# A change to a kernel

A Trainium2 kernel in raw Bass. Each change is traced through the code before it is run; then its result is given, and at the end why.

## The inputs

From the reference program:

~~~python
D_MODEL = 2048
BATCH = 1
SEQ = 256
DEPTH = 1
A_HEADS = 16
A_KV_HEADS = 4
A_HEAD_DIM = 64
A_GROUP = A_HEADS // A_KV_HEADS
WINDOW = 128
A_BLOCK = 128
A_Q_WIDTH = A_HEADS * A_HEAD_DIM
A_KV_WIDTH = A_KV_HEADS * A_HEAD_DIM
N_BUCKETS = 32
MAX_DISTANCE = 128
B_HEADS = 4
B_KEY_DIM = 128
B_VAL_DIM = 256
B_QK_WIDTH = B_HEADS * B_KEY_DIM
B_V_WIDTH = B_HEADS * B_VAL_DIM
B_GATE_RANK = 16
B_GATE_TAU = 16.0
B_CHUNK = 64
D_FF = -(-(8 * D_MODEL) // (3 * 256)) * 256
EPS = 1e-6
NEG_INF = -1e30
IN_SPLITS = (A_Q_WIDTH, A_KV_WIDTH, A_KV_WIDTH,
             B_QK_WIDTH, B_QK_WIDTH, B_V_WIDTH, B_GATE_RANK, B_V_WIDTH,
             D_MODEL, D_MODEL)
IN_WIDTH = sum(IN_SPLITS)
CHUNK = 64
Q_BLOCK = 128
CONV_WIDTH = 1024
CONV_K = 3
MLA_HEADS = 16
Q_LORA = 512
KV_LORA = 512
QK_NOPE = 128
QK_ROPE = 64
V_HEAD = 128
MLA_WIDTH = MLA_HEADS * V_HEAD
ROPE_THETA = 10000.0
MEM_TOKENS = 256
MEM_HEADS = 4
MEM_HEAD_DIM = 256
MEM_WIDTH = MEM_HEADS * MEM_HEAD_DIM
def setup_inputs(seed=0):
    out = dict(first_inputs(seed))
    for name, value in second_inputs(seed + 1).items():
        if name != "x":
            out[name + "_2"] = value
    return out
def setup_inputs(seed=0):
    import zlib
    import numpy as np
    out = dict(_drawn_inputs(seed))
    spreads = {}
    factors = {'norm_mix_g': 3.198,
     'sinks': 20.586,
     'b_gate': 3.283,
     'gla_norm_g': 7.158,
     'norm_ffn_g': 3.615,
     'norm_g_2': 4.453,
     'mla_q_norm_g_2': 39.067,
     'mla_kv_norm_g_2': 45.684,
     'mla_qn_nope_g_2': 40.134,
     'mla_qn_rope_g_2': 56.894,
     'mla_kn_nope_g_2': 42.416,
     'mla_kn_rope_g_2': 60.505,
     'mem_norm_g_2': 36.856,
     'mem_qn_g_2': 38.818,
     'mem_kn_g_2': 44.351}
    for name, (base, spread) in spreads.items():
        noise = np.random.default_rng([zlib.crc32(name.encode()), seed]).standard_normal(out[name].shape)
        drawn = base * np.exp(spread * noise) if base else spread * noise
        out[name] = __import__('jax').numpy.asarray(drawn.astype(out[name].dtype))
    for name, factor in factors.items():
        out[name] = (out[name] * factor).astype(out[name].dtype)
    return out
~~~

## The kernel

This version passes the check below. Parts that the changes do not touch are left out, as marked.

~~~python
from contextlib import ExitStack, contextmanager
import numpy as np
import concourse.bass as bass
from concourse import mybir
ALU = mybir.AluOpType
ACT = mybir.ActivationFunctionType
AX = mybir.AxisListType
F32 = mybir.dt.float32
F32R = mybir.dt.float32r
I32 = mybir.dt.int32
P = 128
S = 256
# ... lines 13 to 15 left out
CW = 512
NEG = -1e30
EPS = 1e-6
AH, AKV, AD = 16, 4, 64
AG = AH // AKV
BH, BK, BV = 4, 128, 256
RANK = 16
TAU = 16.0
FF = 5632
FT = FF // P
# ... lines 26 to 35 left out
MH, DN, DR, DV = 16, 128, 64, 128
# ... lines 37 to 57 left out
CQ_HEAD = 10
# ... lines 59 to 71 left out
    at, cols, o = {}, [], 0
    for name, a in parts.items():
        a = np.asarray(a, np.float32)
        at[name] = (o, a.shape[1])
# ... lines 76 to 89 left out
class Count:
    def __init__(self):
        self.n, self.i, self.stride = 0, None, 0
    def at(self, k=0):
        v = self.n + k
        return v if self.i is None else v + self.i * self.stride
    def next(self, by=1):
        self.n += by
        return self.at()
    def rounds(self, size, k=0):
        v = (self.n + k) // size
        return v if self.i is None else v + self.i * (self.stride // size)
    def slot(self, size, k=0):
        assert self.stride % size == 0
        return (self.n + k) % size
@contextmanager
def engine_loop(eng, n, counts):
    starts = {c: c.n for c in counts}
    with eng.Fori(0, n) as i:
        for c, by in counts.items():
            c.i, c.stride = i, by
        yield i
        for c, by in counts.items():
            assert c.n - starts[c] == by, (c.n - starts[c], by)
    for c, by in counts.items():
        c.i, c.stride, c.n = None, 0, starts[c] + n * by
def need(eng, sem, value):
    if isinstance(value, int) and value <= 0:
        return
    eng.wait_ge(sem, value)
# ... lines 120 to 123 left out
        self.grans = kts // per
def segments():
# ... lines 126 to 156 left out
    mla = []
# ... lines 158 to 170 left out
GATED = {"ob": "silu", "gate_a": "sigmoid", "ge": "sigmoid", "mz": "silu", "gc": "sigmoid", "gm": "sigmoid"}
# ... lines 172 to 176 left out
def build(nc, ap, out, scratch):
    SEG = segments()
    ALL = [(c, k) for _, n, cs in SEG for k in range(n) for c in cs]
    with ExitStack() as ctx:
        def sb(name, shape, dt=F32):
            return ctx.enter_context(nc.sbuf_tensor(name, shape, dt))
        def sem(name):
            return ctx.enter_context(nc.semaphore(name))
# ... lines 185 to 193 left out
        etmp = sb("etmp", [P, T, CW])
# ... lines 195 to 212 left out
        va = area(28, 2).rearrange("p (t n) -> p t n", t=T)
# ... lines 214 to 239 left out
        cgt = area(0, 4).rearrange("p (t n) -> p t n", t=T)
# ... lines 241 to 250 left out
        qs = area(0, 3).rearrange("p (t n) -> p t n", t=T)
# ... lines 252 to 262 left out
        acc = [ctx.enter_context(nc.psum_tensor(f"acc{i}", [P, T, 512], F32)) for i in range(2)]
        bankt = ctx.enter_context(nc.psum_tensor("banks", [P, 4, 512], F32))
# ... lines 265 to 271 stand in the diff
        astep = sem("astep")
        x_in, c_in, g_in, small_in = sem("x_in"), sem("c_in"), sem("g_in"), sem("small_in")
        b_in, b_row, b_ready = sem("b_in"), sem("b_row"), sem("b_ready")
        gla_in, mem_in, fin_in = sem("gla_in"), sem("mem_in"), sem("fin_in")
        x_split = sem("x_split")
        stored = sem("stored")
        out_ready = sem("out_ready")
# ... lines 279 to 285 left out
        def _(sp):
            sp.dma_start(xres[:], ap["x"].rearrange("(t p) n -> p t n", p=P)).then_inc(x_in, 16)
            G = Count()
# ... lines 289 to 324 left out
        def _(pe):
            G, C, U, XS = Count(), Count(), Count(), Count()
            mm = pe.matmul
            def granule(c, g, bank, first_k=0, last_k=None):
                pe.wait_ge(lo_done, G.at(1))
# ... lines 330 to 342 left out
                last.then_inc(w_used, 1)
                G.n += 1
            def low_rank(c):
                pe.wait_ge(lo_done, G.at(1))
                s = G.slot(SPL)
                hi = w_hi[:, s, 0:KT * RANK].rearrange("p (k n) -> p k n", k=KT)
                lo = w_lo[:, s, 0:KT * RANK].rearrange("p (k n) -> p k n", k=KT)
                o = acc[C.slot(2)][0:RANK, 0, 0:S]
                for kt in range(KT):
                    mm(o, hi[:, kt, :], XH["A"][:, kt, :], start=(kt == 0), stop=False)
                    mm(o, lo[:, kt, :], XH["A"][:, kt, :], start=False, stop=False)
                    last = mm(o, hi[:, kt, :], XL["A"][:, kt, :], start=False, stop=(kt == KT - 1))
# ... lines 355 to 361 stand in the diff
                pe.wait_ge(unit_src, U.at(2))
                need(pe, unit_free, U.at(-2))
                ko = [bankt[:, U.slot(4, t), 0:DR] for t in range(T)]
                pe.wait_ge(lo_done, G.at(2))
                ks = G.slot(SPL, 1)
# ... lines 367 to 391 left out
                last, _ = both(head, head.grans - 1, 0, 0)
                last.then_inc(w_used, 1)
                G.n += 1
                pe.wait_ge(lo_done, G.at(2))
                last, end = both(rest, 0, KT, CQ_HEAD)
                last.then_inc(w_used, 2)
                end.then_inc(unit_done, T)
                G.n += 2
                U.n += T
                for g in range(1, rest.grans):
# ... lines 402 to 408 stand in the diff
                    return
                for g in range(c.grans):
                    granule(c, g, C.slot(2))
                C.n += 1
            def run(name):
                n, chunks = next((n, cc) for nm, n, cc in SEG if nm == name)
# ... lines 415 to 424 left out
            def background(*chunks):
                for c in chunks:
                    if isinstance(c, str):
                        c = next(x for x in singles if x.name == c)
                    behind.extend((c, g) for g in range(c.grans))
            behind = []
# ... lines 431 to 437 stand in the diff
                        granule(c, g, C.slot(2))
                    if g == c.grans - 1:
# ... lines 440 to 471 left out
            def turn_quarter(v):
# ... lines 473 to 479 stand in the diff
                    if g == 2:
# ... lines 481 to 483 left out
            def product_and_turn(name, total, into):
# ... lines 485 to 596 left out
            with engine_loop(pe, (n - 1) // 2, {G: 32, C: 4, U: 4}):
                for _ in range(2):
                    chunk(chunks[0])
                    for _ in range(2):
                        unit(turn_pair)
# ... lines 602 to 608 stand in the diff
                for k in range(4):
                    if k == 0:
                        XS.n += 1
                        pe.wait_ge(x_split, XS.at(0))
                    for half in range(2):
                        pe.wait_ge(lo_done, G.at(1))
                        s = G.slot(SPL)
# ... lines 616 to 626 left out
                        last.then_inc(w_used, 1)
# ... lines 628 to 689 left out
            run("mem_out")
            def find(name):
# ... lines 692 to 698 stand in the diff
                        unit(turn_pair)
                        if more:
# ... lines 701 to 837 left out
            def slot(self, k=0):
                return stage[:, self.U.slot(4, k), :]
        @block.scalar
        def _(act):
            act.dma_start(cst[:], ap["const"]).then_inc(c_in, 16)
            o = 0
            for nm, rows in GAINS:
                act.dma_start(grow[o:o + rows, :], ap[nm].rearrange("(r p) -> r p", p=P)).then_inc(g_in, 16)
# ... lines 846 to 856 left out
            def split(n):
                s, r = W.G.slot(SPL), W.G.slot(RAW)
                act.wait_ge(landed[r], (W.G.rounds(RAW) + 1) * 16)
# ... lines 860 to 863 left out
            def split_unit(dst, kt, gain=None):
# ... lines 865 to 869 left out
                else:
                    for k in range(2):
                        ins = act.activation(XH[dst][:, kt + k, :], b[:, k * S:(k + 1) * S], ACT.Copy,
                                             scale=gcol[:, gain + k:gain + k + 1])
# ... lines 874 to 876 left out
            def norm_split(dst, kt0, kts, gain, back=()):
                for p in range(kts // 2 + 2):
                    if back and p < kts // 2:
                        W.back(back[p])
                    if p >= 2:
                        split_unit(dst, kt0 + 2 * (p - 2), None if gain is None else gain + 2 * (p - 2))
            def product_and_turn(dst, gain=None):
                for k in range(4):
                    plain()
                    W.some(1)
                    for p in range(2):
# ... lines 888 to 893 stand in the diff
                if half is None:
                    ins = act.activation(dst, acc[W.C.slot(2)][:], ACT.Tanh, scale=0.5)
                else:
                    for t in range(T):
# ... lines 898 to 905 stand in the diff
                    done_chunk()
# ... lines 907 to 915 stand in the diff
                    w, o = width(h)
                    act.activation(work[:, o:o + w], work[:, o:o + w], ACT.Exp, bias=sm[:, 16 + h:17 + h],
# ... lines 918 to 926 stand in the diff
            W.split_next()
# ... lines 928 to 959 left out
            act.dma_start(w_up17[0:RANK, :], ap["w_gate_up"]).then_inc(gla_in, 16)
            act.dma_start(w_up17[RANK:RANK + 1, :], ap["b_gate"].rearrange("(a n) -> a n", a=1)).then_inc(gla_in, 16)
# ... lines 962 to 967 left out
            for t in range(T):
                act.wait_ge(act_req, W.R.at(1))
                act.activation(gtmp[:, t, :], gtmp[:, t, :], ACT.Exp, scale=-1.0).then_inc(astep, 1)
# ... lines 971 to 974 left out
            for t in range(T):
# ... lines 976 to 979 left out
                act.activation(gtmp[:, 1, :], W.bank(), ACT.Exp, scale=-1.0).then_inc(act_done, 1)
# ... lines 981 to 1007 left out
            def ffn_pass(units=2):
                W.split_next()
                evac_tanh(None, r_half)
                W.more()
                done_chunk()
                skip_units(units)
# ... lines 1014 to 1020 stand in the diff
            ffn_pass()
            ffn_pass()
            skip_units(2)
            def down_pass(q, i, last=False):
# ... lines 1025 to 1032 left out
                for _ in range(8):
# ... lines 1034 to 1036 left out
            with engine_loop(act, (FT // 4 - 3) // 2, {W.G: 16, W.R: 2}) as i:
                down_pass(0, i * 8 + 8)
# ... lines 1039 to 1044 stand in the diff
            done_chunk()
            W.split_next()
            skip_units(2)
            done_chunk()
# ... lines 1049 to 1077 left out
                    W.R.next()
                    skip_units(1)
# ... lines 1080 to 1085 stand in the diff
                split_unit("B", 8 + 2 * p, GCOL["mla_q_norm_g_2"] + 2 * p)
            plain()
# ... lines 1088 to 1091 left out
            for h in range(2):
                plain()
                if h == 1:
                    W.more()
                    conv_split(0)
# ... lines 1097 to 1108 stand in the diff
                    places.append(side2)
                ks = MLA_BACK[pr % 2]
# ... lines 1111 to 1137 left out
        def _(dve):
            W = Walk(dve)
            V = Count()
            XS = Count()
            SRC, REQ = Count(), Count()
            def split(n):
                s, r = W.G.slot(SPL), W.G.slot(RAW)
                dve.wait_ge(hi_done, W.G.at(1))
# ... lines 1146 to 1148 left out
            def tell(sem_):
                dve.sem_inc(sem_, 1)
            def this():
                return ALL[W.next - 2][0]
            TT, TS, STT, CP = dve.tensor_tensor, dve.tensor_scalar, dve.scalar_tensor_tensor, dve.tensor_copy
# ... lines 1154 to 1156 left out
            def rsqrt(n, dim):
                ms, y, q = sm[:, 0:n], sm[:, n:2 * n], sm[:, 96:96 + n]
                TS(ms, ms, 1.0 / dim, EPS, ALU.mult, ALU.add).then_inc(step, 1)
                dve.wait_ge(step, V.next())
                TS(y.bitcast(I32), ms.bitcast(I32), -0.5, 1597463007.0, ALU.mult, ALU.add).then_inc(step, 1)
                dve.wait_ge(step, V.next())
                for _ in range(3):
                    TT(q, y, y, ALU.mult).then_inc(step, 1)
                    dve.wait_ge(step, V.next())
                    STT(q, q, -0.5, ms, ALU.mult, ALU.mult).then_inc(step, 1)
                    dve.wait_ge(step, V.next())
                    STT(y, q, 1.5, y, ALU.add, ALU.mult).then_inc(step, 1)
                    dve.wait_ge(step, V.next())
            def row_rstd(x, w):
                nq = w // CW
                for t in range(T):
                    for q in range(nq):
                        v = x[:, t, q * CW:(q + 1) * CW]
                        ttr(etmp[:, q % 2, :], v, v, sm[:, 4 + t * nq + q:5 + t * nq + q]).then_inc(step, 1)
# ... lines 1176 to 1178 left out
                dve.tensor_reduce(sm[:, 0:2], sm[:, 4:4 + T * nq].rearrange("p (t q) -> p t q", t=T), AX.X, ALU.add).then_inc(step, 1)
# ... lines 1180 to 1187 left out
            def row_end():
                dve.tensor_reduce(sm[:, 0:2], sm[:, 4:12].rearrange("p (t q) -> p t q", t=T), AX.X, ALU.add).then_inc(step, 1)
# ... lines 1190 to 1222 left out
            def norm_split(dst, kt0, kts, gain, x, w, back=(), scaled=False, meanwhile=None):
                if not scaled:
                    row_rstd(x, w)
                def fill(p, s):
# ... lines 1227 to 1229 left out
                    TS(s[:, 1, :], x[:, 1, p * 256:(p + 1) * 256], sm[:, 3:4], None, ALU.mult).then_inc(unit_src, 1)
# ... lines 1231 to 1250 left out
            def ask_tanh(c):
                dve.wait_ge(w_used, W.E.next(c.grans))
                a = acc[W.C.slot(2)]
                W.C.next()
                dve.sem_inc(act_req, 1)
                REQ.n += 1
                dve.wait_ge(act_done, W.R.next())
                return a
            def take_copy(dst, w=CW):
                W.split_next()
# ... lines 1261 to 1272 stand in the diff
                    W.split_next()
# ... lines 1274 to 1295 stand in the diff
                W.split_next()
# ... lines 1297 to 1306 stand in the diff
                if c.name in GATED:
# ... lines 1308 to 1333 stand in the diff
            dve.wait_ge(unit_done, W.U.at(1))
            CP(gcol[:], W.bank()[:, 0:NG]).then_inc(unit_free, 1)
# ... lines 1336 to 1347 left out
            CP(posf, posi[:]).then_inc(step, 1)
            dve.wait_ge(step, V.next())
            for t in range(T):
                TS(ang[:, t * 32:(t + 1) * 32], con("inv_freq"), posf[:, t:t + 1], None, ALU.mult).then_inc(step, 1)
                dve.wait_ge(step, V.next())
            csv = cs[:]
            for k, (shift, add) in enumerate(((0.0, 0.0), (0.25, TWO_PI / 4))):
                TS(turns, ang, 1.0 / TWO_PI, shift, ALU.mult, ALU.add).then_inc(step, 1)
                dve.wait_ge(step, V.next())
                TS(turns, turns, 12582912.0, -12582912.0, ALU.add, ALU.add).then_inc(step, 1)
                dve.wait_ge(step, V.next())
                STT(tmp, turns, -c1, ang, ALU.mult, ALU.add).then_inc(step, 1)
                dve.wait_ge(step, V.next())
                STT(tmp, turns, -c2, tmp, ALU.mult, ALU.add).then_inc(step, 1)
                dve.wait_ge(step, V.next())
                STT(tmp, turns, -c3, tmp, ALU.mult, ALU.add).then_inc(step, 1)
                dve.wait_ge(step, V.next())
                TS(tmp, tmp, add, 3.1415925, ALU.add, ALU.min).then_inc(step, 1)
# ... lines 1366 to 1375 left out
            def take_queries():
                dve.wait_ge(w_used, W.E.next(this().grans))
# ... lines 1378 to 1388 left out
            for j in range(2):
# ... lines 1390 to 1394 left out
                for t in range(T):
                    for half in range(2):
                        slot = W.U.slot(4, first + 2 * t + half)
                        if first and t == 1 and half == 1:
                            dve.wait_ge(b_in, 16 * 3)
                            dve.wait_ge(unit_done, W.U.at(1))
                            TT(bias_row, W.bank()[0:AH, 0:BIASW], bmask, ALU.add).then_inc(unit_free, 1)
                            dve.wait_ge(unit_free, W.U.next())
# ... lines 1403 to 1410 stand in the diff
                            ins.then_inc(unit_src, 1)
                            dve.wait_ge(unit_src, SRC.next())
# ... lines 1413 to 1415 left out
            dve.wait_ge(w_used, W.E.next(this().grans))
            a = acc[W.C.slot(2)]
            W.C.next()
            for t in range(T):
                u = stage[:, W.U.slot(4, t), :].rearrange("p (h d n) -> p h d n", h=AKV, d=2)
                k4 = a[:, t, 0:256].rearrange("p (h n) -> p h n", h=AKV)
# ... lines 1422 to 1429 stand in the diff
                CP(kaT[:, :, t * P:(t + 1) * P], W.bank().rearrange("p (h s) -> p h s", h=AKV)).then_inc(unit_free, 1)
                dve.wait_ge(unit_free, W.U.next())
            places = [qb, kb, vb[:, :, 0:CW], vb[:, :, CW:2 * CW], ob[:, :, 0:CW], ob[:, :, CW:2 * CW], glT[0:RANK, :]]
            dve.wait_ge(b_ready, 32)
            for g in range(AKV):
                for b in range(T):
# ... lines 1436 to 1444 left out
                    for u in range(2):
                        dve.wait_ge(unit_done, W.U.at(1))
                        bt = bias_t[:, AG * g:AG * (g + 1), 256 - nk:256].rearrange("p (a b) k -> p b a k", b=2)[:, u]
                        TT(work[:, u * 2 * nk:(u + 1) * 2 * nk].rearrange("p (h k) -> p h k", h=2),
                                W.bank()[:, 0:2 * nk].rearrange("p (h k) -> p h k", h=2), bt, ALU.add).then_inc(unit_free, 1)
# ... lines 1450 to 1460 left out
                    TS(sm[:, 16:20], sm[:, 16:20], -1.0, None, ALU.mult).then_inc(step, 1)
# ... lines 1462 to 1470 left out
                    TT(sm[:, 24:28], sm[:, 24:28], sm[:, 32:36], ALU.add).then_inc(step, 1)
# ... lines 1472 to 1475 left out
                    for u in range(b + 1):
                        dve.wait_ge(unit_done, W.U.at(1))
                        CP(work[:, 1024 + u * 512:1024 + (u + 1) * 512], W.bank()).then_inc(unit_free, 1)
# ... lines 1479 to 1484 left out
                    scale = sm[:, 24:28].rearrange("p (b a) -> p a b", b=2).unsqueeze(3).to_broadcast([P, 2, 2, AD])
                    TT(y.rearrange("p (a b n) -> p a b n", a=2, b=2), W.bank()[:, 0:256].rearrange("p (a b n) -> p a b n", a=2, b=2),
                       scale, ALU.mult).then_inc(unit_free, 1)
# ... lines 1488 to 1507 left out
            TS(gla_g, gla_g, 0.5, None, ALU.mult).then_inc(step, 1)
            dve.wait_ge(step, V.next())
            for t in range(T):
                dve.wait_ge(unit_done, W.U.at(1))
                z = W.bank()
                TS(loga[:, t, :], z, 0.0, None, ALU.min).then_inc(step, 1)
                dve.wait_ge(step, V.next())
                STT(gtmp[:, t, :], loga[:, t, :], -2.0, z, ALU.mult, ALU.add).then_inc(step, 1)
# ... lines 1516 to 1521 left out
                TS(loga[:, t, :], loga[:, t, :], 1.0 / TAU, None, ALU.mult).then_inc(unit_free, 1)
                dve.wait_ge(unit_free, W.U.next())
            for t in range(T):
# ... lines 1525 to 1533 left out
                STT(qb[:, t, :], qb[:, t, :], float(BK) ** -0.5, gtmp[:, 0, :], ALU.mult, ALU.mult).then_inc(unit_free, 1)
# ... lines 1535 to 1549 left out
                for dst in (qdT, kdT):
                    dve.wait_ge(unit_done, W.U.at(1))
                    CP(dst[:, :, t * P:(t + 1) * P], W.bank().rearrange("p (h s) -> p h s", h=BH)).then_inc(unit_free, 1)
# ... lines 1553 to 1562 left out
            for h in range(BH):
# ... lines 1564 to 1572 left out
                def new_state(n, h=h):
# ... lines 1574 to 1576 left out
                    if n == 0:
                        CP(state[:, 1, :], W.bank()[:, 0:BV]).then_inc(unit_free, 1)
                        dve.wait_ge(unit_free, W.U.next())
                    else:
                        STT(state[:, (n + 1) % 2, :], state[:, n % 2, :], dec[:, h * 4 + n:h * 4 + n + 1],
                                 W.bank()[:, 0:BV], ALU.mult, ALU.add).then_inc(unit_free, 1)
                        dve.wait_ge(unit_free, W.U.next())
                def take_out(t, h=h):
# ... lines 1585 to 1588 left out
                    CP(og[:, t, :], W.bank()[:, 0:BV]).then_inc(unit_free, 1)
                    dve.wait_ge(unit_free, W.U.next())
                    ttr(etmp[:, 0, 0:BV], og[:, t, :], og[:, t, :], sm[:, t:t + 1]).then_inc(step, 1)
# ... lines 1592 to 1598 left out
                for t in range(T):
                    STT(og[:, t, :], og[:, t, :], sm[:, 2 + t:3 + t], gla_g, ALU.mult, ALU.mult).then_inc(step, 1)
# ... lines 1601 to 1615 left out
            TS(r_half, sm[:, 2:4], 0.5, None, ALU.mult).then_inc(step, 1)
# ... lines 1617 to 1621 left out
            def take_hidden(i):
                for p in range(2):
                    dve.wait_ge(unit_done, W.U.at(1))
                    CP(ffT[:, bass.ds(i * 4 + 2 * p, 2), :], W.bank().rearrange("p (k s) -> p k s", k=2)).then_inc(unit_free, 1)
                    dve.wait_ge(unit_free, W.U.next())
            def ffn_pass(i, first=False):
# ... lines 1628 to 1632 left out
                dve.wait_ge(w_used, W.E.next(up_c.grans))
                a = acc[W.C.slot(2)]
# ... lines 1635 to 1642 stand in the diff
            n = FF // CW
            ffn_pass(0, True)
            with engine_loop(dve, (n - 3) // 2, {W.G: 32, W.E: 32, W.C: 4, W.U: 4, W.R: 2, SRC: 4, REQ: 2}) as i:
# ... lines 1646 to 1651 left out
            def down_pass(q, i, lagged):
                if lagged:
                    dve.wait_ge(w_used, W.G.at(-8))
# ... lines 1655 to 1677 left out
            dve.wait_ge(w_used, W.E.at(0))
# ... lines 1679 to 1695 left out
            def turn_keys(j):
                for hh in range(2):
                    dve.wait_ge(unit_done, W.U.at(1))
                    b = W.bank()
                    for k in range(2):
                        g = GCOL["mem_kn_g_2"] + k
                        ins = TS(memkT[:, 2 * j + hh, k, :], b[:, k * S:(k + 1) * S], gcol[:, g:g + 1], None, ALU.mult)
                    ins.then_inc(unit_free, 1)
                    dve.wait_ge(unit_free, W.U.next())
            kx = work[:, 0:1024].rearrange("p (t n) -> p t n", t=T)
            def take_keys():
# ... lines 1707 to 1714 stand in the diff
                for hh in range(2):
                    s = stage[:, W.U.slot(4, hh), :].rearrange("p (t n) -> p t n", t=T)
                    TS(s[:, 0, :], kx[:, 0, hh * ED:(hh + 1) * ED], sm[:, 4 + hh:5 + hh], None, ALU.mult)
                    TS(s[:, 1, :], kx[:, 1, hh * ED:(hh + 1) * ED], sm[:, 6 + hh:7 + hh], None, ALU.mult).then_inc(unit_src, 1)
# ... lines 1719 to 1730 left out
            CP(sm[:, 110:112], sm[:, 2:4]).then_inc(step, 1)
# ... lines 1732 to 1739 left out
            CP(sm[:, 2:4], sm[:, 110:112]).then_inc(step, 1)
# ... lines 1741 to 1744 left out
            for h2 in range(2):
                take_silu(ezs)
                W.split_next()
                dve.wait_ge(w_used, W.E.next(this().grans))
# ... lines 1749 to 1756 stand in the diff
                rsqrt(4, ED)
                for t in range(T):
                    for hh in range(2):
                        TS(qx[:, t, hh * ED:(hh + 1) * ED], qx[:, t, hh * ED:(hh + 1) * ED], sm[:, 4 + 2 * t + hh:5 + 2 * t + hh], None, ALU.mult).then_inc(step, 1)
                        dve.wait_ge(step, V.next())
                for hh in range(2):
                    CP(W.slot().rearrange("p (t n) -> p t n", t=T), qx[:, :, hh * ED:(hh + 1) * ED]).then_inc(unit_src, 1)
# ... lines 1764 to 1775 left out
                    TS(work[:, 0:512], W.bank(), float(ED) ** -0.5, None, ALU.mult).then_inc(unit_free, 1)
# ... lines 1777 to 1791 left out
                    CP(work[:, 1024:1536], W.bank()).then_inc(unit_free, 1)
# ... lines 1793 to 1823 left out
            def stage_pair(x):
                for p in range(2):
                    CP(stage[:, W.U.slot(4, p), :].rearrange("p (t n) -> p t n", t=T), x[:, :, p * 256:(p + 1) * 256]).then_inc(unit_src, 1)
# ... lines 1827 to 1829 left out
            def conv_half(h):
                take_copy(cgt)
                if h == 1:
                    W.more()
                    conv_split(0)
                W.split_next()
# ... lines 1836 to 1843 stand in the diff
                    dve.wait_ge(unit_done, W.U.at(1))
                    CP(vT[:, 2 * p:2 * p + 2, 2:S + 2], W.bank().rearrange("p (k s) -> p k s", k=2)).then_inc(unit_free, 1)
                    dve.wait_ge(unit_free, W.U.next())
                for j in range(CONVK):
                    for kt in range(4):
                        g = GCOL["conv_w_2"] + 8 * j + 4 * h + kt
                        y, v = cvT[:, kt * S:(kt + 1) * S], vT[:, kt, j:S + j]
                        if j == 0:
                            ins = TS(y, v, gcol[:, g:g + 1], None, ALU.mult)
                        else:
                            ins = STT(y, v, gcol[:, g:g + 1], y, ALU.mult, ALU.add)
                    ins.then_inc(step, 1)
                    dve.wait_ge(step, V.next())
# ... lines 1857 to 1864 stand in the diff
            def stage_normed(x):
                row_rstd(x, LORA)
                for p in range(2):
                    s = stage[:, W.U.slot(4, p), :].rearrange("p (t n) -> p t n", t=T)
                    for t in range(T):
                        ins = TS(s[:, t, :], x[:, t, p * 256:(p + 1) * 256], sm[:, 2 + t:3 + t], None, ALU.mult)
# ... lines 1871 to 1895 left out
            W.split_next()
            W.split_next()
# ... lines 1898 to 1905 stand in the diff
                dve.wait_ge(unit_free, W.U.next())
            stage_normed(cgt)
# ... lines 1908 to 1910 left out
            for t in range(T):
                ttr(etmp[:, 1, 0:DR], kr[:, t, :], kr[:, t, :], sm[:, t:t + 1]).then_inc(step, 1)
                dve.wait_ge(step, V.next())
            rsqrt(2, DR)
            for t in range(T):
                STT(kr[:, t, :], kr[:, t, :], sm[:, 2 + t:3 + t], rope_g[:, 1, :], ALU.mult, ALU.mult).then_inc(step, 1)
# ... lines 1917 to 1919 left out
            CP(twice[:, :, 1, :], twice[:, :, 0, :]).then_inc(step, 1)
# ... lines 1921 to 1930 left out
            CP(krT, W.bank()[:, 0:S]).then_inc(unit_free, 1)
# ... lines 1932 to 1934 left out
            mla_cc = next(cc for nm, _, cc in SEG if nm == "mla")
            def mla_pair(i, pr, uq, ukv, *others):
                ks = MLA_BACK[pr % 2]
                turn = i == 0 and pr == 0
                if pr == 0:
                    W.ahead(2 if turn else 4)
# ... lines 1941 to 1948 stand in the diff
                W.C.next()
                kv4 = a[:].rearrange("p t (h n) -> p t h n", h=2)
# ... lines 1951 to 1958 stand in the diff
                j = i * 2 + pr // 2
                gate, total = cols(silz, j), cols(merged2, j)
                places.extend([gate] if pr % 2 == 0 else [(side2, total)])
                W.back(ks[0])
                for t in range(T):
                    for h in range(2):
                        for q, (x, n, o) in enumerate(((qs[:, t, h * 192:h * 192 + DN], DN, 0),
# ... lines 1966 to 1970 left out
                TS(sm[:, 4:8], sm[:, 4:8], float(DN) / DR, None, ALU.mult).then_inc(step, 1)
# ... lines 1972 to 2002 left out
                CP(qrT, W.bank()[:, 0:S]).then_inc(unit_free, 1)
# ... lines 2004 to 2013 left out
                for h in range(2):
# ... lines 2015 to 2017 left out
                    STT(work[:, o:o + P], b[:, 0:P], MLA_SCALE, con("mla_mask"), ALU.mult, ALU.add).then_inc(step, 1)
                    dve.wait_ge(step, V.next())
                    TS(work[:, o + P:o + 2 * P], b[:, P:2 * P], MLA_SCALE, None, ALU.mult).then_inc(step, 1)
                    dve.wait_ge(step, V.next())
                    STT(work[:, o + 2 * P:o + 3 * P], b[:, 2 * P:3 * P], MLA_SCALE, con("mla_mask"), ALU.mult, ALU.add).then_inc(unit_free, 1)
# ... lines 2023 to 2040 left out
                for h in range(2):
                    dve.wait_ge(unit_done, W.U.at(1))
                    CP(work[:, 1024 + h * 384:1024 + (h + 1) * 384], W.bank()[:, 0:384]).then_inc(unit_free, 1)
# ... lines 2044 to 2089 left out
    given.update(const=CONST, onehot=ONEHOT, bias_mask=BIAS_MASK)
# ... lines 2091 to 2098 left out
~~~

## The check

Each version is built for the chip and then run in the instruction-level simulator with its race detector on. The run must end, and the outputs must be finite and agree with the reference within bounds. A version can fail by a data race, a semaphore race, a deadlock, NaN or inf, wrong values, a read of memory that it has not written, or a refusal by the build. The simulator fills memory that was never written with NaN and refuses most reads of bytes that still belong to an earlier tile.

## Change 1, to the kernel above

~~~diff
--- before.py
+++ after.py
@@ -265,7 +265,7 @@
         landed = [sem(f"landed{i}") for i in range(RAW)]
         hi_done, lo_done = sem("hi_done"), sem("lo_done")
         w_used = sem("w_used")
-        acc_free = sem("acc_free")
+        acc_free = [sem("acc_free0"), sem("acc_free1")]
         unit_src, unit_done, unit_free = sem("unit_src"), sem("unit_done"), sem("unit_free")
         act_req, act_done = sem("act_req"), sem("act_done")
         step = sem("step")
@@ -355,7 +355,7 @@
                 last.then_inc(w_used, 1)
                 G.n += 1
             def queries_and_rope_key(head, rest):
-                need(pe, acc_free, C.at(-1))
+                need(pe, acc_free[C.slot(2)], C.rounds(2))
                 bank = C.slot(2)
                 for g in range(head.grans - 1):
                     granule(head, g, bank, last_k=KT)
@@ -402,7 +402,7 @@
                     granule(rest, g, bank, first_k=-1)
                 C.n += 1
             def chunk(c):
-                need(pe, acc_free, C.at(-1))
+                need(pe, acc_free[C.slot(2)], C.rounds(2))
                 if c.name == "glow":
                     low_rank(c)
                     C.n += 1
@@ -431,7 +431,7 @@
             def back(k):
                 for c, g in behind[0:k]:
                     if g == 0:
-                        need(pe, acc_free, C.at(-1))
+                        need(pe, acc_free[C.slot(2)], C.rounds(2))
                     if c.name == "glow":
                         low_rank(c)
                     else:
@@ -473,7 +473,7 @@
                 unit(turn_from(v, 0))
                 unit(turn_from(v, 256))
             def with_turn(c, v, waits=()):
-                need(pe, acc_free, C.at(-1))
+                need(pe, acc_free[C.slot(2)], C.rounds(2))
                 for g in range(c.grans):
                     if g in waits:
                         activations()
@@ -602,7 +602,8 @@
                     chunk(chunks[1])
             for _ in range(2):
                 unit(turn_pair)
-            need(pe, acc_free, C.at(0))
+            need(pe, acc_free[0], C.rounds(2, 1))
+            need(pe, acc_free[1], C.rounds(2))
             need(pe, unit_free, U.at(0))
             DG = [acc[0][:, 0, :], acc[0][:, 1, :], acc[1][:, 0, :], acc[1][:, 1, :]] + [bankt[:, k, :] for k in range(4)]
             def down(first, last_pass):
@@ -692,7 +693,7 @@
                 return next(c for c in singles if c.name == name)
             def with_pair(name, at, more=None):
                 c = find(name)
-                need(pe, acc_free, C.at(-1))
+                need(pe, acc_free[C.slot(2)], C.rounds(2))
                 for g in range(c.grans):
                     if g == at:
                         unit(turn_pair)
@@ -888,6 +889,9 @@
                         split_unit(dst, 4 * k + 2 * p, None if gain is None else gain + 4 * k + 2 * p)
             def skip_units(n):
                 W.U.n += n
+            def evac_gate(dst, c):
+                act.wait_ge(w_used, W.E.at(c.grans))
+                act.activation(dst, acc[W.C.slot(2)][:], ACT.Tanh, scale=0.5).then_inc(acc_free[W.C.slot(2)], 1)
             def evac_tanh(dst=None, half=None):
                 act.wait_ge(act_req, W.R.at(1))
                 dst = etmp[:] if dst is None else dst
@@ -898,8 +902,9 @@
                         ins = act.activation(dst[:, t, :], acc[W.C.slot(2)][:, t, :], ACT.Tanh, scale=half[:, t:t + 1])
                 ins.then_inc(act_done, 1)
                 W.R.n += 1
-            def done_chunk():
+            def done_chunk(c=None):
                 W.C.n += 1
+                W.E.n += (c or ALL[W.next - 2][0]).grans
             def plain(n=1):
                 for _ in range(n):
                     W.split_next()
@@ -907,9 +912,12 @@
             def gated(*into):
                 for dst in into or (None,):
                     W.split_next()
-                    evac_tanh(dst)
+                    if dst is None:
+                        evac_tanh()
+                    else:
+                        evac_gate(dst, ALL[W.next - 2][0])
+                    done_chunk()
                     W.more()
-                    done_chunk()
             def softmax(heads, width, off=0):
                 for h in range(heads):
                     act.wait_ge(act_req, W.R.at(1))
@@ -918,9 +926,11 @@
                                           accum_out=sm[:, 24 + h:25 + h]).then_inc(act_done, 1)
                     W.R.next()
             def take(c):
-                if c.name in GATED:
-                    evac_tanh(None if GATED[c.name] == "silu" else places.pop(0))
-                done_chunk()
+                if GATED.get(c.name) == "silu":
+                    evac_tanh()
+                elif c.name in GATED:
+                    evac_gate(places.pop(0), c)
+                done_chunk(c)
             W.take = take
             places = [cols(merged1, k) for k in range(3)]
             skip_units(1)
@@ -1014,7 +1024,7 @@
                 plain()
             n = FF // CW
             ffn_pass(0)
-            with engine_loop(act, (n - 3) // 2, {W.G: 32, W.C: 4, W.R: 2, W.U: 4}):
+            with engine_loop(act, (n - 3) // 2, {W.G: 32, W.E: 32, W.C: 4, W.R: 2, W.U: 4}):
                 ffn_pass()
                 ffn_pass()
             W.next += 2 * (n - 5)
@@ -1039,6 +1049,7 @@
                 down_pass(1, i * 8 + 12)
             down_pass(0, FT - 4, True)
             W.next += FT // 4 - 1
+            W.E.n += 2 * FT
             W.split_next()
             norm_split("B", 0, KT, GCOL["mem_norm_g_2"])
             W.split_next()
@@ -1080,6 +1091,7 @@
             W.split_next()
             W.split_next()
             skip_units(T)
+            W.E.n += (CQ_HEAD // 2) + 1
             plain()
             W.more()
             for p in range(2):
@@ -1097,12 +1109,14 @@
                 plain(2)
                 skip_units(2)
                 gated()
+            mla_cc = next(cc for nm, _, cc in SEG if nm == "mla")
             def mla_pair(pr, turn=False):
+                o = (0, 3, 7, 10)[pr]
                 if pr == 0:
                     W.ahead(2 if turn else 4)
-                done_chunk()
+                done_chunk(mla_cc[o])
                 W.background(1 + pr % 2, False, 2)
-                done_chunk()
+                done_chunk(mla_cc[o + 1])
                 if turn:
                     conv_split(1)
                 if pr % 2:
@@ -1261,12 +1275,18 @@
                 dve.wait_ge(w_used, W.E.next(this().grans))
                 a = acc[W.C.slot(2)]
                 W.C.next()
-                CP(dst, a[:, :, 0:w]).then_inc(acc_free, 1)
-                dve.wait_ge(acc_free, W.C.at(0))
+                CP(dst, a[:, :, 0:w]).then_inc(acc_free[W.C.slot(2, -1)], 1)
+                dve.wait_ge(acc_free[W.C.slot(2, -1)], W.C.rounds(2, 1))
+            gates = []
+            def leave_gate(c):
+                W.E.next(c.grans)
+                W.C.next()
+                gates.append((acc_free[W.C.slot(2, -1)], W.C.rounds(2, 1)))
+            def wait_gate():
+                dve.wait_ge(*gates.pop(0))
             def take_sigmoid():
                 W.split_next()
-                ask_tanh(this())
-                tell(acc_free)
+                leave_gate(this())
                 W.more()
             def take_silu(dst, c=None):
                 if c is None:
@@ -1274,22 +1294,24 @@
                     c = this()
                 a = ask_tanh(c)
                 W.more()
-                STT(dst, etmp[:], 1.0, a[:], ALU.add, ALU.mult).then_inc(acc_free, 1)
-                dve.wait_ge(acc_free, W.C.at(0))
+                STT(dst, etmp[:], 1.0, a[:], ALU.add, ALU.mult).then_inc(acc_free[W.C.slot(2, -1)], 1)
+                dve.wait_ge(acc_free[W.C.slot(2, -1)], W.C.rounds(2, 1))
             def take_times(dst):
                 W.split_next()
                 dve.wait_ge(w_used, W.E.next(this().grans))
                 a = acc[W.C.slot(2)]
                 W.C.next()
-                STT(dst, dst, 1.0, a[:], ALU.add, ALU.mult).then_inc(acc_free, 1)
-                dve.wait_ge(acc_free, W.C.at(0))
+                wait_gate()
+                STT(dst, dst, 1.0, a[:], ALU.add, ALU.mult).then_inc(acc_free[W.C.slot(2, -1)], 1)
+                dve.wait_ge(acc_free[W.C.slot(2, -1)], W.C.rounds(2, 1))
             def take_add_times(dst, side):
                 W.split_next()
                 dve.wait_ge(w_used, W.E.next(this().grans))
                 a = acc[W.C.slot(2)]
                 W.C.next()
-                STT(side, side, 1.0, a[:], ALU.add, ALU.mult).then_inc(acc_free, 1)
-                dve.wait_ge(acc_free, W.C.at(0))
+                wait_gate()
+                STT(side, side, 1.0, a[:], ALU.add, ALU.mult).then_inc(acc_free[W.C.slot(2, -1)], 1)
+                dve.wait_ge(acc_free[W.C.slot(2, -1)], W.C.rounds(2, 1))
                 TT(dst, dst, side, ALU.add).then_inc(step, 1)
                 dve.wait_ge(step, V.next())
             def take_add(dst):
@@ -1297,10 +1319,13 @@
                 dve.wait_ge(w_used, W.E.next(this().grans))
                 a = acc[W.C.slot(2)]
                 W.C.next()
-                STT(dst, a[:], 0.5, dst, ALU.mult, ALU.add).then_inc(acc_free, 1)
-                dve.wait_ge(acc_free, W.C.at(0))
+                STT(dst, a[:], 0.5, dst, ALU.mult, ALU.add).then_inc(acc_free[W.C.slot(2, -1)], 1)
+                dve.wait_ge(acc_free[W.C.slot(2, -1)], W.C.rounds(2, 1))
             def take(c):
-                into = None if GATED.get(c.name) == "sigmoid" else places.pop(0)
+                if GATED.get(c.name) == "sigmoid":
+                    leave_gate(c)
+                    return
+                into = places.pop(0)
                 dve.wait_ge(w_used, W.E.next(c.grans))
                 a = acc[W.C.slot(2)]
                 W.C.next()
@@ -1308,26 +1333,25 @@
                     dve.sem_inc(act_req, 1)
                     REQ.n += 1
                     dve.wait_ge(act_done, W.R.next())
-                    if GATED[c.name] == "silu":
-                        STT(into, etmp[:], 1.0, a[:], ALU.add, ALU.mult).then_inc(acc_free, 1)
-                    else:
-                        dve.sem_inc(acc_free, 1)
+                    STT(into, etmp[:], 1.0, a[:], ALU.add, ALU.mult).then_inc(acc_free[W.C.slot(2, -1)], 1)
                 elif c.name == "conv_out":
                     side, total = into
-                    STT(side, side, 1.0, a[:], ALU.add, ALU.mult).then_inc(acc_free, 1)
-                    dve.wait_ge(acc_free, W.C.at(0))
+                    wait_gate()
+                    STT(side, side, 1.0, a[:], ALU.add, ALU.mult).then_inc(acc_free[W.C.slot(2, -1)], 1)
+                    dve.wait_ge(acc_free[W.C.slot(2, -1)], W.C.rounds(2, 1))
                     TT(total, total, side, ALU.add).then_inc(step, 1)
                     dve.wait_ge(step, V.next())
                     return
                 elif c.name in TIMES:
-                    STT(into, into, 1.0, a[:], ALU.add, ALU.mult).then_inc(acc_free, 1)
+                    wait_gate()
+                    STT(into, into, 1.0, a[:], ALU.add, ALU.mult).then_inc(acc_free[W.C.slot(2, -1)], 1)
                 elif c.name == "glow":
-                    CP(into, a[0:RANK, 0, 0:S]).then_inc(acc_free, 1)
+                    CP(into, a[0:RANK, 0, 0:S]).then_inc(acc_free[W.C.slot(2, -1)], 1)
                 elif c.name == "mem_v":
-                    TS(into, a[:], 0.5, None, ALU.mult).then_inc(acc_free, 1)
+                    TS(into, a[:], 0.5, None, ALU.mult).then_inc(acc_free[W.C.slot(2, -1)], 1)
                 else:
-                    CP(into, a[:, :, 0:c.w]).then_inc(acc_free, 1)
-                dve.wait_ge(acc_free, W.C.at(0))
+                    CP(into, a[:, :, 0:c.w]).then_inc(acc_free[W.C.slot(2, -1)], 1)
+                dve.wait_ge(acc_free[W.C.slot(2, -1)], W.C.rounds(2, 1))
             W.take = take
             dve.sem_inc(unit_src, 1)
             SRC.n += 1
@@ -1403,8 +1427,8 @@
                             tell(b_row)
                         ins = CP(stage[:, slot, 0:256], a[:, t, half * 256:(half + 1) * 256])
                         if t == 1 and half == 1:
-                            ins.then_inc(acc_free, 1)
-                            dve.wait_ge(acc_free, W.C.at(0))
+                            ins.then_inc(acc_free[W.C.slot(2, -1)], 1)
+                            dve.wait_ge(acc_free[W.C.slot(2, -1)], W.C.rounds(2, 1))
                             dve.sem_inc(unit_src, 1)
                             SRC.n += 1
                         else:
@@ -1422,8 +1446,8 @@
                 CP(u[:, :, 0, :], k4)
                 CP(u[:, :, 1, :], k4).then_inc(unit_src, 1)
                 dve.wait_ge(unit_src, SRC.next())
-            CP(va, a[:, :, 256:512]).then_inc(acc_free, 1)
-            dve.wait_ge(acc_free, W.C.at(0))
+            CP(va, a[:, :, 256:512]).then_inc(acc_free[W.C.slot(2, -1)], 1)
+            dve.wait_ge(acc_free[W.C.slot(2, -1)], W.C.rounds(2, 1))
             W.back(3)
             for t in range(T):
                 dve.wait_ge(unit_done, W.U.at(1))
@@ -1635,8 +1659,8 @@
                 W.C.next()
                 for t in range(T):
                     ins = STT(hid[:, t, :], a[:, t, :], r_square[:, t:t + 1], hid[:, t, :], ALU.mult, ALU.mult)
-                ins.then_inc(acc_free, 1)
-                dve.wait_ge(acc_free, W.C.at(0))
+                ins.then_inc(acc_free[W.C.slot(2, -1)], 1)
+                dve.wait_ge(acc_free[W.C.slot(2, -1)], W.C.rounds(2, 1))
                 for p in range(2):
                     CP(stage[:, W.U.slot(4, p), :].rearrange("p (t n) -> p t n", t=T), hid[:, :, p * 256:(p + 1) * 256]).then_inc(unit_src, 1)
                     dve.wait_ge(unit_src, SRC.next())
@@ -1707,8 +1731,8 @@
                 dve.wait_ge(w_used, W.E.next(this().grans))
                 a = acc[W.C.slot(2)]
                 W.C.next()
-                CP(kx, a[:]).then_inc(acc_free, 1)
-                dve.wait_ge(acc_free, W.C.at(0))
+                CP(kx, a[:]).then_inc(acc_free[W.C.slot(2, -1)], 1)
+                dve.wait_ge(acc_free[W.C.slot(2, -1)], W.C.rounds(2, 1))
             def stage_keys():
                 head_norms(kx, 2, ED, ED)
                 rsqrt(4, ED)
@@ -1749,8 +1773,8 @@
                 a = acc[W.C.slot(2)]
                 W.C.next()
                 qx = area(0, 4).rearrange("p (t n) -> p t n", t=T)
-                CP(qx, a[:]).then_inc(acc_free, 1)
-                dve.wait_ge(acc_free, W.C.at(0))
+                CP(qx, a[:]).then_inc(acc_free[W.C.slot(2, -1)], 1)
+                dve.wait_ge(acc_free[W.C.slot(2, -1)], W.C.rounds(2, 1))
                 head_norms(qx, 2, ED, ED)
                 W.background(2)
                 W.back(2)
@@ -1836,8 +1860,8 @@
                 dve.wait_ge(w_used, W.E.next(this().grans))
                 a = acc[W.C.slot(2)]
                 W.C.next()
-                STT(cgt, a[:], 0.5, cgt, ALU.mult, ALU.mult).then_inc(acc_free, 1)
-                dve.wait_ge(acc_free, W.C.at(0))
+                STT(cgt, a[:], 0.5, cgt, ALU.mult, ALU.mult).then_inc(acc_free[W.C.slot(2, -1)], 1)
+                dve.wait_ge(acc_free[W.C.slot(2, -1)], W.C.rounds(2, 1))
                 stage_pair(cgt)
                 take_copy(bgt)
                 for p in range(2):
@@ -1857,8 +1881,8 @@
                 W.split_next()
                 a = ask_tanh(this())
                 W.more()
-                STT(etmp[:], etmp[:], 1.0, a[:], ALU.add, ALU.mult).then_inc(acc_free, 1)
-                dve.wait_ge(acc_free, W.C.at(0))
+                STT(etmp[:], etmp[:], 1.0, a[:], ALU.add, ALU.mult).then_inc(acc_free[W.C.slot(2, -1)], 1)
+                dve.wait_ge(acc_free[W.C.slot(2, -1)], W.C.rounds(2, 1))
                 TT(bgt, bgt, etmp[:], ALU.mult).then_inc(step, 1)
                 dve.wait_ge(step, V.next())
                 stage_pair(bgt)
@@ -1898,8 +1922,8 @@
             dve.wait_ge(w_used, W.E.next(KT // 2 + 1))
             a = acc[W.C.slot(2)]
             W.C.next()
-            CP(cgt, a[:]).then_inc(acc_free, 1)
-            dve.wait_ge(acc_free, W.C.at(0))
+            CP(cgt, a[:]).then_inc(acc_free[W.C.slot(2, -1)], 1)
+            dve.wait_ge(acc_free[W.C.slot(2, -1)], W.C.rounds(2, 1))
             for t in range(T):
                 dve.wait_ge(unit_done, W.U.at(1))
                 CP(kr[:, t, :], W.bank()[:, 0:DR]).then_inc(unit_free, 1)
@@ -1941,8 +1965,8 @@
                 dve.wait_ge(w_used, W.E.next(uq.grans))
                 a = acc[W.C.slot(2)]
                 W.C.next()
-                CP(qs, a[:, :, 0:384]).then_inc(acc_free, 1)
-                dve.wait_ge(acc_free, W.C.at(0))
+                CP(qs, a[:, :, 0:384]).then_inc(acc_free[W.C.slot(2, -1)], 1)
+                dve.wait_ge(acc_free[W.C.slot(2, -1)], W.C.rounds(2, 1))
                 W.background(len(others), False, 2)
                 dve.wait_ge(w_used, W.E.next(ukv.grans))
                 a = acc[W.C.slot(2)]
@@ -1951,8 +1975,8 @@
                 TS(kvv.rearrange("p t (h n) -> p t h n", h=2), kv4[:, :, :, DN:256], 0.5, None, ALU.mult).then_inc(step, 1)
                 dve.wait_ge(step, V.next())
                 kx = kx_mla.rearrange("p (t h n) -> p t h n", t=T, h=2)
-                CP(kx, kv4[:, :, :, 0:DN]).then_inc(acc_free, 1)
-                dve.wait_ge(acc_free, W.C.at(0))
+                CP(kx, kv4[:, :, :, 0:DN]).then_inc(acc_free[W.C.slot(2, -1)], 1)
+                dve.wait_ge(acc_free[W.C.slot(2, -1)], W.C.rounds(2, 1))
                 if turn:
                     conv_split(1)
                     activations()
~~~

### Trace

1. Hunks in order.
- `acc_free` becomes a list of two semaphores.
- PE `queries_and_rope_key`, `chunk`, `back`, `with_turn` and `with_pair` wait on `acc_free[C.slot(2)]` for `C.rounds(2)`. The FFN-down entry waits on both.
- ACT gets `evac_gate` (waits `w_used`, reads `acc`, writes `dst`, increments `acc_free`). `done_chunk` now advances `W.E`. `gated` and `take` use them, and `W.E` enters the FFN loop.
- ACT adds `2 * FT`, then `(CQ_HEAD // 2) + 1`, to `W.E`, and `mla_pair` names its chunks.
- DVE gets `gates`, `leave_gate` and `wait_gate`. Sigmoid takes no longer send `act_req`, and product takes call `wait_gate`.
- Every remaining DVE evacuation increments and waits on the per-slot semaphore.

2. PE counts. Chunk m uses slot m % 2 and needs m // 2 earlier frees of it. m=0: wait 0, skipped by `need`. m=1: 0. m=2: `acc_free[0]` >= 1. m=7: `acc_free[1]` >= 3. In the loop the stride is 4, so `rounds` adds i*2 and `slot` is unchanged. These agree.

3. FFN-down entry with C=n. Even chunks below n number (n+1)//2, which is `rounds(2, 1)`; odd ones number n//2. n=5 gives 3 and 2. Both accumulators are free before `DG` uses them.

4. DVE counts. After `W.C.next()`, chunk m = n-1, slot (n-1) % 2, value (n+1)//2. m=0 gives slot 0, value 1; m=3 gives slot 1, value 2. Each equals m//2+1. The same pair is stored by `leave_gate`.

5. Can ACT and DVE increments of one `acc_free[s]` be confused? Chunk m+2 cannot start on PE before `acc_free[s]` reaches m//2+1, and its evacuator waits for PE through `w_used`. The increments form a chain, whichever engine makes them. A gate wait is met only after ACT's own increment. No semaphore race comes from the split.

6. Does ACT's `W.E` follow `w_used`? A full chunk has KT=16, two per granule, so 8. The FFN loop takes 4 chunks per trip, 32, as `{W.E: 32}` says and as DVE's loop has it. In `ffn_pass` `done_chunk` comes after `W.more()`; neighbouring FFN chunks have equal granules if `more` moves `next`, and its body is left out.

7. Down section: ACT's loop runs (11-3)//2 = 4 trips of 16 granules and there are 11 passes of 8, so 88 = 2*44 = `2 * FT`. Closed.

8. Queries and rope key: `(10 // 2) + 1` = 6. The rest covers kts 10 to 16, 3 granules, added by `plain()` if it names `rest`. The sum is 9, and DVE waits `W.E.next(KT // 2 + 1)` = 9. PE takes head 5, key 1 and rest 3.

9. `mla_pair`: `background(1 + pr % 2, ...)` gives 3, 4, 3, 4 chunks per pair, with starts 0, 3, 7, 10. That matches the tuple.

10. Operands: an ACT Tanh from a PSUM accumulator to fp32 SBUF is what `evac_tanh` already issued, and the Trainium skill's PSUM page lets ScalarE read PSUM. On bank conflicts: for gate m, ACT reads `acc[m % 2]` while PE is held off that slot and DVE reads the other accumulator. Closed.

11. Can the product read its gate too early? `wait_gate()` stands before each `STT` that reads the gate buffer and waits for ACT's completion increment. The read after write is closed.

12. Can ACT write a gate buffer while DVE still uses its old contents? Formerly `act_req` came from DVE at the new gate, after earlier DVE work. `evac_gate` has only `act.wait_ge(w_used, W.E.at(c.grans))`. The removed request took that write-after-read edge with it.

13. `take_times(dst)`: the next gate goes to another column of a merged buffer, so within that series the bytes differ. What held those columns before the first gate is in lines left out.

14. `side2` in MLA: gate chunk m+2 follows `uq` m and `ukv` m+1. PE needs DVE's free of `uq` before m+2, and DVE issues that after the earlier pair's `TT(total, total, side)` and its `step` wait. ACT's write is ordered after that read. Closed.

15. `take_add_times(dst, side)` after `take_sigmoid()`, if gates and products alternate (the calls are in lines left out): gate m, product m+1, gate m+2, product m+3. Take m=0 on even alignment. ACT evacuates gate 0 into `side` and raises `acc_free[0]` to 1. PE computes product 1 in `acc[1]`, then needs only `acc_free[0]` >= 1 for gate 2, which ACT has given. DVE's free of product 1 is not needed.

16. Does the weight split hold PE back? `this()` is `ALL[W.next - 2]`, so the current chunk is one behind the last one split. DVE's `W.split_next()` at the top of `take_add_times` for product 1 has therefore split at least part of gate 2 before the `STT`; its body is left out. There is no `W.more()` in that take. If all of gate 2 is split there, `lo_done` for gate 2 precedes DVE's use of `side`, so PE may finish gate 2 and ACT may pass its `w_used` wait.

17. At that point DVE may still be before `STT(side, side, 1.0, a[:], ...)` or `TT(dst, dst, side, ALU.add)` for product 1. ACT's Tanh for gate 2 writes the gate buffer. If that buffer is the same `side`, nothing orders the two. The Trainium skill's overview page says the engines run in parallel and synchronise only through semaphores. In such a series the middle gates 4 and 6 would repeat this; the last product has no successor gate.

18. Is `side` one buffer over the series? The calls are in lines left out. The parameter is passed beside `dst`, and the MLA counterpart `side2` is a single buffer. Under the old request one buffer would have been enough for such a series. The printed lines make reuse likely but do not settle it.

19. Weighing: slot counts, granule counts and read-after-write edges hold, and no wait cycle was found. The exposed access is ACT's next gate write to `side` against DVE's preceding product and add, which lost its only order with `act_req`. PE's slot waits do not restore it. The forecast is a data race, with a pass remaining possible if the omitted calls alternate the side buffer.

Verdict before the run: it fails with a data race (chance of passing: 36 in 100).

### Result

The version passed the check. It also gave the right result on a Trainium2 chip.

## Why change 1 passed

A near version failed with a data race:

~~~text
PsumBankConflict: PSUM bank conflict (core 0): Activation READ(acc0) and the earlier PE WRITE(acc0) both use PSUM bank 0, partitions 0-31, and nothing orders them: the earlier instruction is PE instruction #10555 and engine Activation is only synchronized with PE instructions through #10546.
Prior Instruction I-10957 :  PE Matmult out=[dt.float32@acc0_set:[[1024, 128], [1, 512]]] in=[dt.float32r@w_hi_set+512:[[4096, 128], [1, 512]], dt.float32r@x_lo_A_set+3328:[[4096, 128], [1, 128]]] start_tensor_calc=False stop_tensor_calc=False tile_size=(128, 128) tile_position=(0, 0) 
[cut]
~~~

From that version to this one:

~~~diff
--- before.py
+++ after.py
@@ -1092,4 +1092,5 @@
             W.split_next()
             skip_units(T)
+            W.E.n += (CQ_HEAD // 2) + 1
             plain()
             W.more()
~~~

The easiest place to break is ACT's private count of `w_used`. `evac_gate` now reads PSUM after `act.wait_ge(w_used, W.E.at(c.grans))`, with no request from DVE, so `W.E` on ACT must include every granule PE has released.

In `queries_and_rope_key` PE increments `w_used` by 5 for the head, by 2 for the key and the first granule of `rest`, and by 2 for the other granules of `rest`: 9, as in DVE's `W.E.next(KT // 2 + 1)`. ACT's `plain()` adds only the 3 of `rest`. The line `W.E.n += (CQ_HEAD // 2) + 1` adds the missing 6.

Without it, every later `evac_gate` waits for a value 6 too low. PE may then still be accumulating. The near version's message shows this: an Activation read of `acc0` against PE's write #10555, with ACT synchronized only through #10546. That write has `stop_tensor_calc=False`, so its group was unfinished. The reader is likely the third `gm` gate; the message does not name the chunk.

The rule comes from the code's counts and the message; the Trainium skill's PSUM page also forbids two engines on one bank and quadrant at once. With the count right, the wait covers the gate's last granule, and `acc_free` keeps PE off that accumulator until Tanh has read it.

The trace in hindsight. The forecast was wrong. Step 15 is right about PE's slot wait, if gates and products alternate. The end of step 16 ("ACT may pass its `w_used` wait"), step 17 ("nothing orders the two") and step 19 ("lost its only order") were not established: they followed DVE's splitting of gate 2 as if it were complete, and left out ACT's own. In `gated`, `W.split_next()` stands before `evac_gate(dst, ALL[W.next - 2][0])`, so ACT first splits the chunk after the gate, at least in part (the body of `split_next` is left out). Each such split starts with `act.wait_ge(landed[r], (W.G.rounds(RAW) + 1) * 16)`, and DVE splits that chunk only after leaving the previous product's take. If a raw slot must be released by DVE before it is reloaded, and `RAW` is below the number of that chunk's granules ACT has split by then (8 if all of it), this orders the Tanh after DVE's `STT` and `TT`. Here `RAW` is 8, so this does not hold; separate side columns, one for each gate, are the likely protection. The clean race check shows no unordered pair in this program, not which reason holds.

Step 18 admitted that reuse was unsettled, yet step 19 made it the forecast. Step 8 had the deciding sum right, 6 plus 3 equals 9, but did not name it as the riskiest point or say what a shortfall would cause. The other counts recheck.

To carry over. When an evacuation stops waiting for another engine's request and waits on a count of its own, check that this count includes every increment, special chunks among them. Before calling a buffer reuse unordered, follow the evacuating engine's own earlier waits as well.
